# A change to a kernel

A Trainium2 kernel in raw Bass. Each change is traced through the code before it is run; then its result is given, and at the end why.

## The inputs

From the reference program:

~~~python
D_MODEL = 1024
BATCH = 1
SEQ = 2048
DEPTH = 1
DEC_BATCH = 8
DEC_SEQ = 8
PAST_LEN = 4096
PAGE_SIZE = 128
HEAD_DIM = 64
H_A = 4
H_B = 6
H_C = 6
D_A = H_A * HEAD_DIM
D_B = H_B * HEAD_DIM
D_C = H_C * HEAD_DIM
D_MIX = D_A + D_B + D_C
D_FF = 4 * D_MODEL
DILATIONS = ((128, 1), (512, 4), (2048, 16))
MAX_WINDOW = 2048
BLK = 128
MLSTM_CHUNK = 128
RMS_EPS = 1e-6
SB_BIAS_INIT = -8.0
PROJ_SIZES = (D_A, D_A, D_A, D_A, H_A, H_A, D_B, D_B, D_B, D_C, D_C, D_C)
PROJ_COLS = sum(PROJ_SIZES)
kernel_name = 'hymba_mlstm_dilated_stickbreaking_step'
_drawn_inputs = setup_inputs
def setup_inputs(seed: int = 0) -> dict:
    key = jax.random.key(seed)
    ks = jax.random.split(key, 24)
    nrm = jax.random.normal
    n_pages = PAST_LEN // PAGE_SIZE
    n_phys = (DEC_BATCH * n_pages * 5) // 4
    wb = min(MAX_WINDOW, PAST_LEN)
    page_table = jax.random.permutation(ks[9], n_phys)[:DEC_BATCH * n_pages]
    page_table = page_table.reshape(DEC_BATCH, n_pages).astype(jnp.int32)
    return {
        'x_prompt': nrm(ks[0], (BATCH, SEQ, D_MODEL), jnp.float32),
        'x_sample': nrm(ks[1], (DEC_BATCH, DEC_SEQ, D_MODEL), jnp.float32),
        'state_mlstm_c': 0.1 * nrm(ks[2], (DEPTH, DEC_BATCH, H_A, HEAD_DIM, HEAD_DIM), jnp.float32),
        'state_mlstm_n': 0.5 * nrm(ks[3], (DEPTH, DEC_BATCH, H_A, HEAD_DIM), jnp.float32),
        'state_mlstm_m': 0.5 * nrm(ks[4], (DEPTH, DEC_BATCH, H_A), jnp.float32),
        'cache_win_k': nrm(ks[5], (DEPTH, DEC_BATCH, wb, H_B, HEAD_DIM), jnp.float32),
        'cache_win_v': nrm(ks[6], (DEPTH, DEC_BATCH, wb, H_B, HEAD_DIM), jnp.float32),
        'cache_sb_k': nrm(ks[7], (DEPTH, n_phys, PAGE_SIZE, H_C, HEAD_DIM), jnp.float32),
        'cache_sb_v': nrm(ks[8], (DEPTH, n_phys, PAGE_SIZE, H_C, HEAD_DIM), jnp.float32),
        'page_table': page_table,
        'w_in': nrm(ks[10], (DEPTH, D_MODEL, PROJ_COLS), jnp.float32) * D_MODEL ** -0.5,
        'b_igate': 0.1 * nrm(ks[11], (DEPTH, H_A), jnp.float32),
        'b_fgate': 3.0 + 0.1 * nrm(ks[12], (DEPTH, H_A), jnp.float32),
        'b_sb': SB_BIAS_INIT + 0.1 * nrm(ks[21], (DEPTH, H_C), jnp.float32),
        'g_mlstm': 1.0 + 0.05 * nrm(ks[13], (DEPTH, D_A), jnp.float32),
        'w_out': nrm(ks[14], (DEPTH, D_MIX, D_MODEL), jnp.float32) * D_MIX ** -0.5,
        'g_pre_mix': 1.0 + 0.05 * nrm(ks[15], (DEPTH, D_MODEL), jnp.float32),
        'g_post_mix': 1.0 + 0.05 * nrm(ks[16], (DEPTH, D_MODEL), jnp.float32),
        'g_pre_mlp': 1.0 + 0.05 * nrm(ks[17], (DEPTH, D_MODEL), jnp.float32),
        'g_post_mlp': 1.0 + 0.05 * nrm(ks[18], (DEPTH, D_MODEL), jnp.float32),
        'w_up': nrm(ks[19], (DEPTH, D_MODEL, D_FF), jnp.float32) * D_MODEL ** -0.5,
        'w_down': nrm(ks[20], (DEPTH, D_FF, D_MODEL), jnp.float32) * D_FF ** -0.5,
    }
def setup_inputs(seed=0):
    import zlib
    import numpy as np
    out = dict(_drawn_inputs(seed))
    spreads = {}
    factors = {'b_sb': 8.0}
    for name, (base, spread) in spreads.items():
        noise = np.random.default_rng([zlib.crc32(name.encode()), seed]).standard_normal(out[name].shape)
        drawn = base * np.exp(spread * noise) if base else spread * noise
        out[name] = __import__('jax').numpy.asarray(drawn.astype(out[name].dtype))
    for name, factor in factors.items():
        out[name] = (out[name] * factor).astype(out[name].dtype)
    return out
~~~

## The kernel

This version passes the check below. Parts that the changes do not touch are left out, as marked.

~~~python
from contextlib import ExitStack
import concourse.bass as bass
from concourse import mybir
F32 = mybir.dt.float32
F32R = mybir.dt.float32r
I32 = mybir.dt.int32
ALU = mybir.AluOpType
ACT = mybir.ActivationFunctionType
AX = mybir.AxisListType
P = 128
D = 1024
KD = D // P
# ... lines 13 to 15 left out
SEQ = 2048
NT = SEQ // P
DB, DT = 8, 8
NS = DB * DT
TP = SEQ + P
FF = 4 * D
KF = FF // P
WIN = 2048
# ... lines 24 to 43 left out
    def sb(self, name, shape, dt=F32):
        return self.ctx.enter_context(self.nc.sbuf_tensor(f"{self.phase}_{name}", shape, dt))
    def ps(self, name, shape):
        return self.ctx.enter_context(self.nc.psum_tensor(f"{self.phase}_{name}", shape, F32))
    def sem(self, name):
        self.sems.append(self.nc.alloc_semaphore(f"{self.phase}_{name}"))
        return self.sems[-1]
# ... lines 51 to 53 left out
def wait_apart(eng, sem, value, passed):
    eng.wait_ge(sem, value)
    eng.sem_inc(passed, 1)
# ... lines 57 to 70 left out
        ident = m.sb("ident", [P, P])
        X = [m.sb(f"X{i}", [P, D]) for i in range(2)]
# ... lines 73 to 79 left out
        eps = m.sb("eps", [P, 1])
# ... lines 81 to 85 left out
        consts = m.sem("consts")
        x_in = [m.sem(f"x_in{i}") for i in range(2)]
        h_in = [m.sem(f"h_in{i}") for i in range(3)]
# ... lines 89 to 91 left out
        wh_ok = m.sem("wh_ok")
        wl_ok = m.sem("wl_ok")
        turned = m.sem("turned")
# ... lines 95 to 140 left out
            def weights(p, k):
                a, e = PASSES[p][0][0], PASSES[p][2][1]
                w = p * KD + k
                if w >= 2:
                    sp.wait_ge(wl_ok, w - 1)
                sp.dma_start(WS[k % 2][:, 0:e - a], A["w_in"][k * P:(k + 1) * P, a:e]).then_inc(ws_in[k % 2], 16)
# ... lines 147 to 245 left out
            def weights(p, k):
                w = p * KD + k
                n = PASSES[p][2][1] - PASSES[p][0][0]
                dve.wait_ge(wh_ok, w + 1)
                dve.scalar_tensor_tensor(out=WL[p % 2][:, k, 0:n], in0=WS[k % 2][:, 0:n], scalar=g_pre[:, k:k + 1],
                                         in1=WH[p % 2][:, k, 0:n].bitcast(F32), op0=ALU.mult, op1=ALU.subtract).then_inc(wl_ok, 1)
# ... lines 252 to 322 left out
    CH = 512
# ... lines 324 to 328 left out
    U = len(units)
# ... lines 330 to 345 left out
        ident = m.sb("ident", [P, P])
# ... lines 347 to 352 left out
        ZP = [m.ps(f"ZP{i}", [P, CH]) for i in range(NB_)]
        YP = [m.ps(f"YP{i}", [P, CH]) for i in range(2)]
        consts = m.sem("consts")
        pads = m.sem("pads")
        passed = m.sem("passed")
# ... lines 358 to 363 left out
        zc_ok = m.sem("zc_ok")
# ... lines 365 to 367 left out
        s_ok = m.sem("s_ok")
# ... lines 369 to 372 left out
        y_out = [m.sem(f"y_out{i}") for i in range(2)]
# ... lines 374 to 427 left out
            def weights(g, u):
                c, k, h, a = units[u]
                act.wait_ge(arg_ok, g * U + u + 1 + NL)
                act.wait_ge(av_ok, g * U + u - NA_ + 1 + AV0)
                act.activation(T[u % NA_][:, a:CH], ZP[u % NB_][:, a:CH], ACT.Exp, bias=bh[:, h:h + 1]).then_inc(a_ok, 1)
            def store(g, c):
                act.wait_ge(yc_ok, g * 4 + c + 3)
                act.dma_start(S["yT"][bass.ds(g + 5, 1), :, c * CH:(c + 1) * CH].rearrange("a p t -> p (a t)"), YS[c % 2][:, :]).then_inc(y_out[c % 2], 16)
# ... lines 436 to 536 left out
def dilated_prompt_phase(nc, A, S, O):
# ... lines 538 to 560 left out
        for trips, first, prev, rows, before in bodies:
# ... lines 562 to 568 left out
    with ExitStack() as ctx:
        m = Mem(nc, ctx, "pb")
        X = [m.sb(f"X{i}", [P, 3, HB // 2, P]) for i in range(4)]
# ... lines 572 to 576 left out
        OT = [m.sb(f"OT{i}", [P, OUTW]) for i in range(2)]
        nm = [m.sb(f"nm{i}", [P, HB]) for i in range(2)]
        mask = m.sb("mask", [P, 256])
        ident = m.sb("ident", [P, P])
        TP_ = m.ps("TP", [P, 2, 512])
        SP = [m.ps(f"SP{i}", [P, 3, 512]) for i in range(2)]
        consts = m.sem("consts")
        zero_ok = m.sem("zero_ok")
        passed, passed_dve, passed_pool = m.sem("passed"), m.sem("passed_dve"), m.sem("passed_pool")
        x_in = [m.sem(f"x_in{i}") for i in range(4)]
# ... lines 587 to 589 left out
        s_ok = m.sem("s_ok")
# ... lines 591 to 735 left out
def dilated_merge_phase(nc, A, S, O):
    W = NB + 2 * HB
    G0 = NA // P
    with ExitStack() as ctx:
        m = Mem(nc, ctx, "pm")
        R = [m.sb(f"R{i}", [P, 3, W]) for i in range(2)]
# ... lines 742 to 746 left out
        Y = [m.sb(f"Y{i}", [P, NB]) for i in range(2)]
        YT = [m.sb(f"YT{i}", [P, 3, P]) for i in range(2)]
        ident = m.sb("ident", [P, P])
        YP = m.ps("YP", [P, 3, P])
        consts = m.sem("consts")
        passed = m.sem("passed")
# ... lines 753 to 758 left out
        y_out = [m.sem(f"y_out{i}") for i in range(2)]
        block = ctx.enter_context(nc.Block())
        STEPS = 11
# ... lines 762 to 835 left out
    R = NS if sample else P
# ... lines 837 to 839 left out
        X = [m.sb(f"X{i}", [P, QB]) for i in range(2)]
        QT = [m.sb(f"QT{i}", [P, 2, R]) for i in range(2)]
        KZ = [m.sb(f"KZ{i}", [P, 2, 2, R]) for i in range(2)]
        bias = m.sb("bias", [P, 2 * HA])
        gm = m.sb("gm", [P, NA])
        eps = m.sb("eps", [P, 1])
        ident, tri, ones, last = (m.sb(x, [P, P]) for x in ("ident", "tri", "ones", "last"))
# ... lines 847 to 889 left out
        x_in = [m.sem(f"x_in{i}") for i in range(2)]
        passed, passed_dve = m.sem("passed"), m.sem("passed_dve")
        y_out = m.sem("y_out")
# ... lines 893 to 967 left out
            def chunk(t, s):
                if not sample:
                    wait_apart(sp, ok["done"], t + 1, passed)
                load(t, s)
# ... lines 972 to 976 left out
            def chunk(t, s):
                x, n = X[s], t + 1
                r = slice(0, R)
                def run(out, in_, func, after, name, **kw):
                    act.wait_ge(ok[after], n)
                    act.activation(out, in_, func, **kw).then_inc(ok[name], 1)
                act.wait_ge(ok["done"], t + 2)
                run(ex[r, :], nf[r, :], ACT.Exp, "nf", "ex")
                run(sp_[r, :], ex[r, :], ACT.Ln, "ex", "sp", bias=1.0)
                run(OG[r, :], x[r, OA:OA + NA], ACT.Exp, "nf", "og", scale=-1.0)
                run(EX[r, :, :], EX[r, :, :], ACT.Exp, "wx", "wex")
                act.wait_ge(ok["ngs"], n)
                for h in range(HA):
                    ins = act.activation(DD[r, h, :], AM[r, h, :], ACT.Exp, bias=ng[r, h:h + 1])
                ins.then_inc(ok["dec"], 1)
                run(EE[r, :, :], EE[r, :, :], ACT.Exp, "ee", "eex")
                run(ST[r, :, :], pA[r, :, 0:R], ACT.Copy, "st", "stc")
                run(rs[r, :], r1[r, :], ACT.Ln, "ssq", "ln", scale=1.0 / HD, bias=eps[r, :])
                run(rs[r, :], rs[r, :], ACT.Exp, "ln", "rsq", scale=-0.5)
                act.wait_ge(ok["done"], t + 3)
                cols = t * P + row0
                for c in range(2 if sample else 1):
                    act.dma_start(S["yT"][0:2, :, bass.ds(cols + c * NS, R)].rearrange("g p t -> p g t"), YT[:, :, :]).then_inc(y_out, 16)
                act.wait_ge(y_out, (t + 1) * 16 + (16 if sample else 0))
                act.sem_inc(ok["drain"], 1)
# ... lines 1002 to 1212 left out
def dilated_sample_phase(nc, A, S, O):
    PAIRS, HT_, TL = 3, 2 * DT, 10
    C = PAIRS * HT_
    with ExitStack() as ctx:
# ... lines 1217 to 1227 left out
        Z = m.sb("Z", [P, TL + 1, C])
# ... lines 1229 to 1234 left out
        ident = m.sb("ident", [P, P])
        ones = m.sb("ones", [P, P])
        KTP = [m.ps(f"KTP{i}", [P, 4, P]) for i in range(4)]
        ZP = m.ps("ZP", [P, TL, C])
        SP = m.ps("SP", [P, 512])
        YP = m.ps("YP", [P, PAIRS, HT_])
# ... lines 1241 to 1243 left out
        passed, passed_pe = m.sem("passed"), m.sem("passed_pe")
        kv_in = [m.sem(f"kv_in{i}") for i in range(2)]
        y_out = m.sem("y_out")
# ... lines 1247 to 1361 left out
            def turn(b, s):
                pe.wait_ge(kv_in[s], (b - s) * 112 + 224)
                for j in range(8):
                    pe.wait_ge(ok["kt_a" if j % 2 == 0 else "kt_v"], b * 4 + j // 2 + 1)
                    for i in range(4 if j < 7 else 2):
                        x = 4 * j + i
                        ins = pe.transpose(KTP[j % 4][:, i, :], K[s][:, x // PAIRS, x % PAIRS * P:(x % PAIRS + 1) * P], ident[:, :])
                    ins.then_inc(ok["kt_ps"], 1)
# ... lines 1370 to 1396 left out
def stick_sample_phase(nc, A, S, O):
    NP, PAIRS, HT_ = 8, 3, 2 * DT
    NG, C = PAGES // NP, PAIRS * HT_
    with ExitStack() as ctx:
# ... lines 1401 to 1414 left out
        SL = [m.sb(f"SL{i}", [P, NP + 1, C]) for i in range(2)]
        AR = m.sb("AR", [P, NP, C])
        T = [m.sb(f"T{i}", [P, NP, C]) for i in range(2)]
        SI = m.sb("SI", [P, DB, C])
# ... lines 1419 to 1421 left out
        ident = m.sb("ident", [P, P])
# ... lines 1423 to 1425 left out
        ZP = m.ps("ZP", [P, NP, C])
        AP_ = m.ps("AP", [P, NP, C])
        YP = [m.ps(f"YP{i}", [P, PAIRS, HT_]) for i in range(2)]
        consts = m.sem("consts")
        t_in = m.sem("t_in")
        passed = m.sem("passed")
# ... lines 1432 to 1443 left out
        zc_ok = m.sem("zc_ok")
# ... lines 1445 to 1447 left out
        s_ok = m.sem("s_ok")
# ... lines 1449 to 1453 left out
        y_out = m.sem("y_out")
# ... lines 1455 to 1467 left out
        def _(pool):
# ... lines 1469 to 1476 left out
            pool.affine_select(out=ntri[:, :], in_=ntri[:, :], compare_op=ALU.is_ge, fill=0.0, base=0,
                               pattern=[[-1, P]], channel_multiplier=1).then_inc(consts, 1)
            pool.wait_ge(consts, 3)
            new = maskn[:, :, :].rearrange("p b (h t) -> p b h t", h=2)
            pool.affine_select(out=new, in_=new, compare_op=ALU.is_ge, fill=NEG, base=0,
                               pattern=[[-DT, DB], [0, 2], [0, DT]], channel_multiplier=1).then_inc(consts, 1)
            pool.wait_ge(consts, 4)
            pool.affine_select(out=new, in_=new, compare_op=ALU.is_gt, fill=NEG, base=0,
                               pattern=[[DT, DB], [0, 2], [1, DT]], channel_multiplier=-1).then_inc(consts, 1)
# ... lines 1486 to 1510 left out
        def _(act):
# ... lines 1512 to 1519 left out
            def weights(n, s):
                act.wait_ge(ar_ok, n + 2)
                act.activation(T[s][:, :, :], AR[:, :, :], ACT.Exp).then_inc(a_ok, 1)
# ... lines 1523 to 1543 left out
        def _(dve):
# ... lines 1545 to 1583 left out
            def output(b, q_next):
                dve.wait_ge(av_ok, (b + 1) * NG + 2)
                for h in range(2):
                    half = slice(h * HD, (h + 1) * HD)
                    src = YP[0][half, :, h * DT:(h + 1) * DT]
# ... lines 1589 to 1594 left out
            def group(b, q, n, nxt):
# ... lines 1596 to 1604 left out
                if q == 0:
                    src = SI[:, bass.ds(b, 1), :].rearrange("p a c -> p (a c)")
                else:
                    src = SL[1 - s][:, NP, :]
# ... lines 1609 to 1664 left out
            def transpose(b, q, n, banks):
                s = q % 2
                for j in banks:
                    if j == 0:
                        pe.wait_ge(k_in[s], (b * (NG // 2) + q // 2) * (16 * NP) + 16 * NP)
                    pe.wait_ge(kt_a if j % 2 == 0 else kt_v, n * 3 + j // 2 + 1)
                    for i in range(4):
                        x = 4 * j + i
                        ins = pe.transpose(KTP[(6 * q + j) % 4][:, i, :], KP[s][:, x // PAIRS, x % PAIRS * P:(x % PAIRS + 1) * P], ident[:, :])
                    ins.then_inc(kt_ps, 1)
# ... lines 1675 to 1697 left out
def mix_out_phase(nc, A, S, O):
    with ExitStack() as ctx:
        m = Mem(nc, ctx, "p3")
        W = m.sb("W", [P, KD, D])
        g_post = m.sb("g_post", [P, D])
        g_mlp = m.sb("g_mlp", [P, KD])
        eps = m.sb("eps", [P, 1])
        ident = m.sb("ident", [P, P])
        Y = [m.sb(f"Y{i}", [P, KD, P]) for i in range(2)]
        X = [m.sb(f"X{i}", [P, D]) for i in range(2)]
# ... lines 1708 to 1710 left out
        H = [m.sb(f"H{i}", [P, KD, P]) for i in range(2)]
        sq = m.sb("sq", [P, D])
        st = [m.sb(f"st{i}", [P, 6]) for i in range(2)]
        Z = [m.ps(f"Z{i}", [P, 2, 512]) for i in range(2)]
        HP = m.ps("HP", [P, 2, 512])
        w_in = m.sem("w_in")
        consts = m.sem("consts")
        passed = m.sem("passed")
        y_in = [m.sem(f"y_in{i}") for i in range(2)]
        z_ok = m.sem("z_ok")
        sq_ok = m.sem("sq_ok")
        root_ok = m.sem("root_ok")
        rec_ok = m.sem("rec_ok")
# ... lines 1724 to 1726 left out
        turned = m.sem("turned")
# ... lines 1728 to 1737 left out
        def _(sp):
# ... lines 1739 to 1742 left out
            def load(t, s):
                cols = bass.ds(t * P, P)
# ... lines 1745 to 1752 left out
            def step(t, s, i, more=True):
                if more:
                    nxt = sp.snap((t + 2) * P) if not isinstance(t, int) else (t + 2) * P
# ... lines 1756 to 1772 left out
        def _(pool):
# ... lines 1774 to 1776 left out
            pool.memset(eps[:, :], EPS).then_inc(consts, 1)
            pool.memset(ident[:, :], 0.0).then_inc(consts, 1)
            pool.wait_ge(consts, 34)
            pool.affine_select(out=ident[:, :], in_=ident[:, :], compare_op=ALU.not_equal, fill=1.0, base=0,
                               pattern=[[-1, P]], channel_multiplier=1).then_inc(consts, 1)
        @block.scalar
        def _(act):
            act.wait_ge(consts, 35)
            def step(t, s, i):
                act.wait_ge(z_ok, t + 1)
                act.activation(sq[:, :], Z[s][:, :, :].rearrange("p a b -> p (a b)"), ACT.Square, accum_out=st[s][:, 0:1]).then_inc(sq_ok, 1)
                act.wait_ge(sq_ok, 2 * t + 1)
                act.activation(st[s][:, 1:2], st[s][:, 0:1], ACT.Sqrt, scale=1.0 / D, bias=eps[:, :]).then_inc(root_ok, 1)
                act.wait_ge(x1_ok, t + 1)
                act.activation(sq[:, :], X1[s][:, :], ACT.Square, accum_out=st[s][:, 3:4]).then_inc(sq_ok, 1)
                act.wait_ge(sq_ok, 2 * t + 2)
                act.activation(st[s][:, 4:5], st[s][:, 3:4], ACT.Sqrt, scale=1.0 / D, bias=eps[:, :]).then_inc(root_ok, 1)
            steps(act, step)
        @block.vector
        def _(dve):
            dve.sem_inc(h_ok, 1)
            dve.wait_ge(consts, 35)
            def step(t, s, i):
                dve.wait_ge(root_ok, 2 * t + 1)
                dve.reciprocal(st[s][:, 2:3], st[s][:, 1:2]).then_inc(rec_ok, 1)
                dve.wait_ge(rec_ok, 2 * t + 1)
                dve.scalar_tensor_tensor(out=V[:, :], in0=Z[s][:, :, :].rearrange("p a b -> p (a b)"), scalar=st[s][:, 2:3],
                                         in1=g_post[:, :], op0=ALU.mult, op1=ALU.mult).then_inc(v_ok, 1)
# ... lines 1805 to 1810 left out
                dve.tensor_tensor(X1[s][:, :], V[:, :], X[s][:, :], ALU.add).then_inc(x1_ok, 1)
                dve.wait_ge(root_ok, 2 * t + 2)
                dve.reciprocal(st[s][:, 5:6], st[s][:, 4:5]).then_inc(rec_ok, 1)
                dve.wait_ge(rec_ok, 2 * t + 2)
                dve.tensor_scalar(XN[s][:, :], X1[s][:, :], st[s][:, 5:6], None, ALU.mult).then_inc(xn_ok, 1)
                dve.wait_ge(turned, t + 1)
# ... lines 1817 to 1823 left out
        def _(pe):
# ... lines 1825 to 1827 left out
            def project(t, s, i):
                pe.wait_ge(y_in[s], 32 * i + 32 + (16 if isinstance(t, int) and t == NT else 0))
                pe.wait_ge(v_ok, t + 1)
                for h in range(2):
                    for k in range(KD):
                        ins = pe.matmul(Z[s][:, h, :], Y[s][:, k, :], W[:, k, h * 512:h * 512 + 512], start=(k == 0), stop=(k == KD - 1))
                ins.then_inc(z_ok, 1)
            def turn(t, s):
                pe.wait_ge(xn_ok, t + 1)
                pe.wait_ge(h_ok, t + 1)
                for k in range(KD):
                    ins = pe.transpose(HP[:, k // 4, (k % 4) * P:(k % 4 + 1) * P], XN[s][:, k * P:(k + 1) * P], ident[:, :])
                ins.then_inc(turned, 1)
            project(0, 0, 0)
            with pe.Fori(0, NT // 2 - 1) as i:
                for s in range(2):
                    project(i * 2 + s + 1, 1 - s, i + s)
                    turn(i * 2 + s, s)
            project(NT - 1, 1, NT // 2 - 1)
            turn(NT - 2, 0)
            project(NT, 0, NT // 2)
# ... lines 1849 to 1880 stand in the diff
        hh_ok = m.sem("hh_ok")
        hl_ok = m.sem("hl_ok")
        wh_ok = m.sem("wh_ok")
# ... lines 1884 to 2093 stand in the diff
        ("xh", (NT + 1, P, D)),
        ("xl", (NT + 1, P, D)),
        ("qkT", (GROUPS, P, TP)),
        ("br", (3, SEQ, NB + 2 * HB)),
        ("yT", (KD, P, TP)),
        ("x1", (TP, D)),
        ("hT", (KD, P, TP)))}
    project_phase(nc, A, S, O)
    stick_prompt_phase(nc, A, S, O)
    dilated_prompt_phase(nc, A, S, O)
    dilated_merge_phase(nc, A, S, O)
    mlstm_chunks(nc, A, S, O, False)
    mlstm_chunks(nc, A, S, O, True)
    dilated_sample_phase(nc, A, S, O)
    stick_sample_phase(nc, A, S, O)
    mix_out_phase(nc, A, S, O)
    mlp_phase(nc, A, S, O)
_INS = [("x_prompt", "x_prompt", (SEQ, D)), ("x_sample", "x_sample", (NS, D)),
        ("state_c", "state_mlstm_c", (DB, HA, HD, HD)), ("state_n", "state_mlstm_n", (DB, HA, HD)),
        ("state_m", "state_mlstm_m", (DB, HA)),
        ("cache_win_k", "cache_win_k", (DB, WIN, NB)), ("cache_win_v", "cache_win_v", (DB, WIN, NB)),
        ("cache_sb_k", "cache_sb_k", (-1, PAGE, NC)), ("cache_sb_v", "cache_sb_v", (-1, PAGE, NC)),
        ("page_table", "page_table", (DB, PAGES)),
        ("w_in", "w_in", (D, COLS)), ("b_igate", "b_igate", (HA,)), ("b_fgate", "b_fgate", (HA,)), ("b_sb", "b_sb", (HC,)),
        ("g_mlstm", "g_mlstm", (NA,)), ("w_out", "w_out", (D, D)),
        ("g_pre_mix", "g_pre_mix", (D,)), ("g_post_mix", "g_post_mix", (D,)),
        ("g_pre_mlp", "g_pre_mlp", (D,)), ("g_post_mlp", "g_post_mlp", (D,)),
# ... lines 2121 to 2133 left out
    arrays, A, O = {}, {}, {}
# ... lines 2135 to 2140 left out
    for name, shape, _ in _OUTS:
        O[name] = nc.dram_tensor(f"out_{name}", shape, F32, kind="ExternalOutput").ap()
# ... lines 2143 to 2145 left out
~~~

## The check

Each version is built for the chip and then run in the instruction-level simulator with its race detector on. The run must end, and the outputs must be finite and agree with the reference within bounds. A version can fail by a data race, a semaphore race, a deadlock, NaN or inf, wrong values, a read of memory that it has not written, or a refusal by the build. The simulator fills memory that was never written with NaN and refuses most reads of bytes that still belong to an earlier tile.

## Change 1, to the kernel above

~~~diff
--- before.py
+++ after.py
@@ -1849,32 +1849,50 @@
             turn(NT - 1, 1)
             turn(NT, 0)
 def mlp_phase(nc, A, S, O):
-    CH, NCH = 512, SEQ // 512
-    assert 2 * NCH == DB
-    RU, RD = 2, 4
+    CH = 424
+    TOKENS = SEQ + NS
+    NCH = -(-TOKENS // CH)
+    N = [min(CH, TOKENS - c * CH) for c in range(NCH)]
+    RU, RD, RS, RT = 2, 4, 3, 3
+    TQ = 4
+    STEPS = 2 * KF
+    NEXT = 40
+    def tiles(c):
+        out, t = [], c * CH
+        while t < min(c * CH + CH, SEQ):
+            rows = min(P, c * CH + N[c] - t, SEQ - t)
+            out.append((t - c * CH, rows, O["y_prompt"][t:t + rows, :]))
+            t += rows
+        if c == NCH - 1:
+            out.append((SEQ - c * CH, NS, O["y_sample"][:, :]))
+        return out
+    assert all(len(tiles(c)) == TQ for c in range(NCH))
     with ExitStack() as ctx:
         m = Mem(nc, ctx, "p4")
         g_post = m.sb("g_post", [P, D])
         eps = m.sb("eps", [P, 1])
+        ident = m.sb("ident", [P, P])
         WU = [m.sb(f"WU{i}", [P, KD, P]) for i in range(RU)]
         WUH = [m.sb(f"WUH{i}", [P, KD, P], F32R) for i in range(RU)]
         WUL = [m.sb(f"WUL{i}", [P, KD, P], F32R) for i in range(RU)]
-        WD = [m.sb(f"WD{i}", [P, CH]) for i in range(RD)]
-        H = m.sb("H", [P, KD, CH])
+        WD = m.sb("WD", [P, RD, 512])
+        WDH = [m.sb(f"WDH{i}", [P, 512], F32R) for i in range(RS)]
+        WDL = [m.sb(f"WDL{i}", [P, 512], F32R) for i in range(RS)]
+        HZ = m.sb("HZ", [P, KD, CH])
         HI = m.sb("HI", [P, KD, CH], F32R)
         LO = m.sb("LO", [P, KD, CH], F32R)
-        U = m.sb("U", [P, KF, CH])
-        Z = [m.sb(f"Z{i}", [P, D]) for i in range(4)]
-        X = [m.sb(f"X{i}", [P, D]) for i in range(4)]
-        sq = m.sb("sq", [P, 512])
-        st = [m.sb(f"st{i}", [P, 5]) for i in range(4)]
-        UP = [m.ps(f"UP{i}", [P, CH]) for i in range(4)]
-        ZP = [m.ps(f"ZP{i}", [P, 512]) for i in range(4)]
+        UH = m.sb("UH", [P, KF, CH], F32R)
+        UL = m.sb("UL", [P, KF, CH], F32R)
+        R = [m.sb(f"R{i}", [P, CH]) for i in range(RT)]
+        X = m.sb("X", [P, D])
+        Y = m.sb("Y", [P, D])
+        st = [m.sb(f"st{i}", [P, 3]) for i in range(2)]
+        PS = [m.ps(f"PS{i}", [P, 2, 512]) for i in range(4)]
         consts = m.sem("consts")
-        passed = m.sem("passed")
         moved = m.sem("moved")
         wu_in = [m.sem(f"wu_in{i}") for i in range(RU)]
         wd_in = [m.sem(f"wd_in{i}") for i in range(RD)]
+        h0_in = [m.sem(f"h0_in{i}") for i in range(KD // 2)]
         h_in = m.sem("h_in")
         x_in = m.sem("x_in")
         g_in = m.sem("g_in")
@@ -1884,210 +1902,314 @@
         wl_ok = m.sem("wl_ok")
         dh_ok = m.sem("dh_ok")
         dl_ok = m.sem("dl_ok")
+        up_ok = m.sem("up_ok")
         r_ok = m.sem("r_ok")
-        up_ok = m.sem("up_ok")
-        u_ok = m.sem("u_ok")
-        dn_step = m.sem("dn_step")
-        zsq_ok = m.sem("zsq_ok")
-        zc_ok = m.sem("zc_ok")
-        sum_ok = m.sem("sum_ok")
+        s_ok = m.sem("s_ok")
+        uh_ok = m.sem("uh_ok")
+        ul_ok = m.sem("ul_ok")
+        dn_ok = m.sem("dn_ok")
+        za_ok = m.sem("za_ok")
+        zv_ok = m.sem("zv_ok")
+        turned = m.sem("turned")
+        sq_ok = m.sem("sq_ok")
         root_ok = m.sem("root_ok")
         rec_ok = m.sem("rec_ok")
         zn_ok = m.sem("zn_ok")
         y_ok = m.sem("y_ok")
         y_out = m.sem("y_out")
-        y_free = m.sem("y_free")
         block = ctx.enter_context(nc.Block())
+        def bank(c, i):
+            return PS[2 * (c % 2) + i // 2][:, i % 2, :]
+        def turned_tile(c, q):
+            return PS[(2 * (c % 2) + q) % 4] if c == NCH - 1 else PS[2 * (c % 2) + q % 2]
+        def x_tile(c, q):
+            if c < NCH - 1 or q == 0:
+                return X[:, :]
+            if q < 3:
+                return WU[q - 1][:, :, :].rearrange("p k n -> p (k n)")
+            return WD[:, 0:2, :].rearrange("p a n -> p (a n)")
         @block.sync
         def _(sp):
-            def up(c, f, slot, used):
-                sp.wait_ge(used, c * KF + f + 1)
-                sp.dma_start(WU[slot][:, :, :], A["w_up"][:, bass.ds(f * P, P)].rearrange("(k p) n -> p k n", p=P)).then_inc(wu_in[slot], 16)
-            def down(c, h, f, slot):
-                sp.wait_ge(dl_ok, (c * 2 + h) * KF + f + 1)
-                sp.dma_start(WD[slot][:, :], A["w_down"][bass.ds(f * P, P), bass.ds(h * 512, 512)]).then_inc(wd_in[slot], 16)
-            def chunk(c, used):
-                with sp.Fori(0, KF // RU) as j:
-                    for q in range(RU):
-                        up(c, j * RU + q, q, used)
-                for h in range(2):
-                    with sp.Fori(0, KF // RD) as j:
-                        for q in range(RD):
-                            down(c, h, j * RD + q, q)
-            with sp.Fori(0, NCH) as c:
-                chunk(c, wl_ok)
-            chunk(NCH, up_ok)
+            def up(c, f):
+                u = c * KF + f
+                if u >= RU:
+                    sp.wait_ge(wl_ok, u + 1 - RU)
+                sp.dma_start(WU[u % RU][:, :, :], A["w_up"][:, f * P:(f + 1) * P].rearrange("(k p) n -> p k n", p=P)).then_inc(wu_in[u % RU], 16)
+            def down(c, j):
+                g, (h, f) = c * STEPS + j, divmod(j, KF)
+                if g >= RD:
+                    sp.wait_ge(dl_ok, g + 1 - RD)
+                sp.dma_start(WD[:, g % RD, :], A["w_down"][f * P:(f + 1) * P, h * 512:h * 512 + 512]).then_inc(wd_in[g % RD], 16)
+            def load_h(c, k, n, landed):
+                sp.dma_start(HZ[:, k:k + n, 0:N[c]], S["hT"][k:k + n, :, c * CH:c * CH + N[c]].rearrange("g p t -> p g t")).then_inc(landed, 16)
+            def load_x(c, q):
+                off, rows, _ = tiles(c)[q]
+                sp.dma_start(x_tile(c, q)[0:rows, :], S["x1"][c * CH + off:c * CH + off + rows, :]).then_inc(x_in, 16)
+            def store(c, q):
+                _, rows, dst = tiles(c)[q]
+                sp.wait_ge(y_ok, c * TQ + q + 1)
+                sp.dma_start(dst, x_tile(c, q)[0:rows, :]).then_inc(y_out, 16)
+            for k in range(0, KD, 2):
+                load_h(0, k, 2, h0_in[k // 2])
+                if k < 2 * RU:
+                    up(0, k // 2)
+            for c in range(NCH):
+                for f in range(KF):
+                    if f >= RU:
+                        up(c, f)
+                    if c and f >= 2 and (f - 2) % 3 == 0:
+                        q = (f - 2) // 3
+                        if 1 <= q <= TQ:
+                            store(c - 1, q - 1)
+                        if q < TQ:
+                            if (c - 1) * TQ + q:
+                                sp.wait_ge(y_out, 16 * ((c - 1) * TQ + q))
+                            load_x(c - 1, q)
+                    if f == 16 and c + 1 < NCH:
+                        sp.wait_ge(hl_ok, (c + 1) * KD)
+                        if c:
+                            sp.wait_ge(turned, c * TQ)
+                        load_h(c + 1, 0, KD, h_in)
+                    if f == 27:
+                        for j in range(RD):
+                            down(c, j)
+                for j in range(STEPS):
+                    if j + RD < STEPS:
+                        down(c, j + RD)
+                    if j == NEXT and c + 1 < NCH:
+                        up(c + 1, 0)
+                        up(c + 1, 1)
+                    if j == NEXT and c + 1 == NCH:
+                        sp.wait_ge(y_out, 16 * c * TQ)
+                        load_x(c, 0)
+                        sp.wait_ge(wl_ok, NCH * KF)
+                        load_x(c, 1)
+                        load_x(c, 2)
+            sp.wait_ge(dl_ok, NCH * STEPS)
+            load_x(NCH - 1, TQ - 1)
+            for q in range(TQ):
+                store(NCH - 1, q)
+            sp.wait_ge(y_out, 16 * NCH * TQ)
         @block.gpsimd
         def _(pool):
             pool.memset(eps[:, :], EPS).then_inc(consts, 1)
-            for q in range(RU):
-                pool.sem_inc(up_ok, 1)
-            pool.sem_inc(dn_step, RD)
-            with pool.Fori(0, NCH) as c:
-                with pool.Fori(0, KF // RU) as j:
-                    for q in range(RU):
-                        wait_apart(pool, wu_in[q], (c * (KF // RU) + j) * 16 + 16, passed)
-                        wait_apart(pool, up_ok, c * KF + j * RU + q + 1, passed)
-                        pool.tensor_copy(WUH[q][:, :, :], WU[q][:, :, :]).then_inc(wh_ok, 1)
+            pool.memset(ident[:, :], 0.0).then_inc(consts, 1)
+            pool.wait_ge(consts, 2)
+            pool.affine_select(out=ident[:, :], in_=ident[:, :], compare_op=ALU.not_equal, fill=1.0, base=0,
+                               pattern=[[-1, P]], channel_multiplier=1).then_inc(consts, 1)
+            def weights(c, f):
+                u = c * KF + f
+                pool.wait_ge(wu_in[u % RU], (u // RU + 1) * 16)
+                if u >= RU:
+                    pool.wait_ge(up_ok, u + 1 - RU)
+                pool.tensor_copy(WUH[u % RU][:, :, :], WU[u % RU][:, :, :]).then_inc(wh_ok, 1)
+            def hidden(c, f):
+                u = c * KF + f
+                pool.wait_ge(s_ok, u + 1)
+                pool.tensor_copy(UH[:, f, 0:N[c]], R[u % RT][:, 0:N[c]]).then_inc(uh_ok, 1)
+            for f in range(RU):
+                weights(0, f)
+            for c in range(NCH):
+                for f in range(KF):
+                    if f + RU < KF:
+                        weights(c, f + RU)
+                    hidden(c, f)
+                if c + 1 < NCH:
+                    for f in range(RU):
+                        weights(c + 1, f)
         @block.scalar
         def _(act):
-            act.sem_inc(y_free, 1)
-            act.sem_inc(r_ok, 4)
-            act.sem_inc(zsq_ok, 4)
             act.dma_start(g_post[:, :], row_bcast(A["g_post_mlp"], P)).then_inc(g_in, 16)
-            act.wait_ge(consts, 1)
-            def load_h(c, n):
-                act.wait_ge(hl_ok, c * (KD // 2))
-                act.dma_start(H[:, :, 0:n], S["hT"][:, :, bass.ds(c * CH, n)].rearrange("g p t -> p g t")).then_inc(h_in, 16)
-            def move(b, j):
-                rows = (WIN - DT) // (KF // RD)
+            act.wait_ge(consts, 3)
+            def move(i):
+                b, j = divmod(i, 8)
+                rows = (WIN - DT) // 8
                 for dst, src in (("s_wk", "cache_win_k"), ("s_wv", "cache_win_v")):
-                    to = O[dst][bass.ds(b, 1), bass.ds(j * rows, rows), :].rearrange("b (a w) c -> (b a) (w c)", w=5)
-                    of = A[src][bass.ds(b, 1), bass.ds(j * rows + DT, rows), :].rearrange("b (a w) c -> (b a) (w c)", w=5)
+                    to = O[dst][b:b + 1, j * rows:(j + 1) * rows, :].rearrange("b (a w) c -> (b a) (w c)", w=5)
+                    of = A[src][b:b + 1, j * rows + DT:(j + 1) * rows + DT, :].rearrange("b (a w) c -> (b a) (w c)", w=5)
                     act.dma_start(to, of).then_inc(moved, 16)
-            def high_h(c, n):
-                act.wait_ge(h_in, c * 16 + 16)
-                for k in range(0, KD, 2):
-                    act.activation(HI[:, k:k + 2, 0:n], H[:, k:k + 2, 0:n], ACT.Copy).then_inc(hh_ok, 1)
-            def load_x(c, tiles):
-                for q in range(tiles):
-                    act.dma_start(X[q][:, :], S["x1"][bass.ds(c * CH + q * P, P), :]).then_inc(x_in, 16)
-            def chunk(c, tiles, n, nxt, dst, rows):
-                with act.Fori(0, KF // 4) as j:
-                    for q in range(4):
-                        f = j * 4 + q
-                        u = U[:, bass.ds(f, 1), 0:n].rearrange("p a n -> p (a n)")
-                        wait_apart(act, up_ok, c * KF + f + 1 + RU, passed)
-                        act.activation(u, UP[q][:, 0:n], ACT.Relu).then_inc(r_ok, 1)
-                        wait_apart(act, r_ok, c * KF + f + 1 + 4, passed)
-                        act.activation(u, u, ACT.Square).then_inc(u_ok, 1)
-                if nxt:
-                    load_h(c + 1, nxt[1])
-                wait_apart(act, up_ok, c * KF + KF + RU, passed)
-                wait_apart(act, u_ok, c * KF + KF, passed)
-                for h in range(2):
-                    with act.Fori(0, KF // RD) as j:
-                        if n == CH:
-                            move(c * 2 + h, j)
-                        for q in range(RD):
-                            wait_apart(act, dn_step, (c * 2 + h) * KF + j * RD + q + 1, passed)
-                            wait_apart(act, wd_in[q], ((c * 2 + h) * (KF // RD) + j) * 16 + 16, passed)
-                            u = U[:, bass.ds(j * RD + q, 1), 0:n].rearrange("p a n -> p (a n)")
-                            act.activation(HI[:, q, 0:n], u, ACT.Copy)
-                            act.activation(HI[:, RD + q, :], WD[q][:, :], ACT.Copy).then_inc(dh_ok, 1)
-                    for q in range(tiles):
-                        act.wait_ge(dn_step, (c * 2 + h + 1) * KF + RD)
-                        act.wait_ge(zsq_ok, c * 8 + h * tiles + q + 4)
-                        act.activation(sq[:, :], ZP[q][:, :], ACT.Square, accum_out=st[q][:, h:h + 1]).then_inc(zsq_ok, 1)
-                if nxt and nxt[1] == CH:
-                    high_h(c + 1, nxt[1])
-                for q in range(tiles):
-                    act.wait_ge(sum_ok, c * 4 + q + 1)
-                    act.activation(st[q][:, 3:4], st[q][:, 2:3], ACT.Sqrt, scale=1.0 / D, bias=eps[:, :]).then_inc(root_ok, 1)
-                for q in range(tiles):
-                    act.wait_ge(y_ok, c * 4 + q + 1)
-                    act.dma_start(dst(c, q), Z[q][0:rows, :]).then_inc(y_out, 16)
-                if nxt:
-                    load_x(c + 1, nxt[0])
-                act.wait_ge(y_out, c * 64 + 16 * tiles)
-                act.sem_inc(y_free, 1)
-            to_prompt = lambda c, q: O["y_prompt"][bass.ds(c * CH + q * P, P), :]
-            act.dma_start(H[:, :, :], S["hT"][:, :, 0:CH].rearrange("g p t -> p g t")).then_inc(h_in, 16)
-            load_x(0, 4)
-            high_h(0, CH)
-            with act.Fori(0, NCH - 1) as c:
-                chunk(c, 4, CH, (4, CH), to_prompt, P)
-            chunk(NCH - 1, 4, CH, (1, P), to_prompt, P)
-            chunk(NCH, 1, P, None, lambda c, q: O["y_sample"][:, :], NS)
-            act.wait_ge(moved, 16 * 2 * DB * (KF // RD))
+            def high_h(c, k):
+                if c:
+                    act.wait_ge(h_in, 16 * c)
+                    act.wait_ge(up_ok, c * KF)
+                else:
+                    act.wait_ge(h0_in[k // 2], 16)
+                act.activation(HI[:, k, 0:N[c]], HZ[:, k, 0:N[c]], ACT.Copy).then_inc(hh_ok, 1)
+            def hidden(c, f):
+                u = c * KF + f
+                r = R[u % RT][:, 0:N[c]]
+                act.wait_ge(up_ok, u + 1)
+                if u >= RT:
+                    act.wait_ge(ul_ok, u + 1 - RT)
+                act.activation(r, bank(c, f % 4)[:, 0:N[c]], ACT.Relu).then_inc(r_ok, 1)
+                act.wait_ge(r_ok, u + 1)
+                act.activation(r, r, ACT.Square).then_inc(s_ok, 1)
+            def high_down(c, j):
+                g = c * STEPS + j
+                act.wait_ge(wd_in[g % RD], (g // RD + 1) * 16)
+                if g >= RS:
+                    act.wait_ge(dn_ok, g + 1 - RS)
+                act.activation(WDH[g % RS][:, :], WD[:, g % RD, :], ACT.Copy).then_inc(dh_ok, 1)
+            def evict(c, h):
+                act.wait_ge(dn_ok, c * STEPS + (h + 1) * KF)
+                if h == 0 and c + 1 < NCH:
+                    act.wait_ge(hl_ok, (c + 2) * KD)
+                for i in (0, 2):
+                    act.activation(HZ[:, 4 * h + i, 0:N[c]], bank(c + 1 - h, i)[:, 0:N[c]], ACT.Copy).then_inc(za_ok, 1)
+            def square(c, q):
+                t = c * TQ + q
+                rows = tiles(c)[q][1]
+                act.wait_ge(turned, t + 1)
+                if t:
+                    act.wait_ge(y_ok, t)
+                act.activation(Y[0:rows, :], turned_tile(c, q)[0:rows, :, :].rearrange("p a b -> p (a b)"), ACT.Square,
+                               accum_out=st[t % 2][0:rows, 0:1]).then_inc(sq_ok, 1)
+                act.wait_ge(sq_ok, t + 1)
+                act.activation(st[t % 2][0:rows, 1:2], st[t % 2][0:rows, 0:1], ACT.Sqrt, scale=1.0 / D,
+                               bias=eps[0:rows, :]).then_inc(root_ok, 1)
+            for k in range(KD):
+                high_h(0, k)
+            moves = 0
+            for c in range(NCH):
+                for f in range(KF):
+                    hidden(c, f)
+                    if c and f >= 3 and (f - 3) % 3 == 0 and (f - 3) // 3 < TQ:
+                        square(c - 1, (f - 3) // 3)
+                    if f == 28:
+                        for j in range(RS):
+                            high_down(c, j)
+                for j in range(STEPS):
+                    if j == KF:
+                        evict(c, 0)
+                    if j + RS < STEPS:
+                        high_down(c, j + RS)
+                    if j < 2 * KD and j % 2 and c + 1 < NCH:
+                        high_h(c + 1, j // 2)
+                    if j % 4 == 2 and moves < 8 * DB:
+                        move(moves)
+                        moves += 1
+                evict(c, 1)
+            for q in range(TQ):
+                square(NCH - 1, q)
+            assert moves == 8 * DB
+            act.wait_ge(moved, 16 * 2 * 8 * DB)
         @block.vector
         def _(dve):
-            dve.sem_inc(wl_ok, RU)
-            dve.sem_inc(dl_ok, RD)
-            dve.sem_inc(zc_ok, 4)
+            def low_h(c, k):
+                dve.wait_ge(hh_ok, c * KD + k + 1)
+                dve.tensor_tensor(LO[:, k, 0:N[c]], HZ[:, k, 0:N[c]], HI[:, k, 0:N[c]].bitcast(F32), ALU.subtract).then_inc(hl_ok, 1)
+            def weights(c, f):
+                u = c * KF + f
+                dve.wait_ge(wh_ok, u + 1)
+                dve.tensor_tensor(WUL[u % RU][:, :, :], WU[u % RU][:, :, :], WUH[u % RU][:, :, :].bitcast(F32), ALU.subtract).then_inc(wl_ok, 1)
+            def hidden(c, f):
+                u = c * KF + f
+                dve.wait_ge(uh_ok, u + 1)
+                dve.tensor_tensor(UL[:, f, 0:N[c]], R[u % RT][:, 0:N[c]], UH[:, f, 0:N[c]].bitcast(F32), ALU.subtract).then_inc(ul_ok, 1)
+            def low_down(c, j):
+                g = c * STEPS + j
+                dve.wait_ge(dh_ok, g + 1)
+                dve.tensor_tensor(WDL[g % RS][:, :], WD[:, g % RD, :], WDH[g % RS][:, :].bitcast(F32), ALU.subtract).then_inc(dl_ok, 1)
+            def evict(c, h):
+                dve.wait_ge(dn_ok, c * STEPS + (h + 1) * KF)
+                for i in (1, 3):
+                    dve.tensor_copy(HZ[:, 4 * h + i, 0:N[c]], bank(c + 1 - h, i)[:, 0:N[c]]).then_inc(zv_ok, 1)
+            def finish(c, q):
+                t = c * TQ + q
+                rows = tiles(c)[q][1]
+                s = st[t % 2]
+                dve.wait_ge(root_ok, t + 1)
+                dve.reciprocal(s[0:rows, 2:3], s[0:rows, 1:2]).then_inc(rec_ok, 1)
+                dve.wait_ge(rec_ok, t + 1)
+                dve.scalar_tensor_tensor(out=Y[0:rows, :], in0=turned_tile(c, q)[0:rows, :, :].rearrange("p a b -> p (a b)"), scalar=s[0:rows, 2:3],
+                                         in1=g_post[0:rows, :], op0=ALU.mult, op1=ALU.mult).then_inc(zn_ok, 1)
+                dve.wait_ge(zn_ok, t + 1)
+                dve.wait_ge(x_in, 16 * (t + 1) if c < NCH - 1 else 16 * NCH * TQ)
+                dve.tensor_tensor(x_tile(c, q)[0:rows, :], Y[0:rows, :], x_tile(c, q)[0:rows, :], ALU.add).then_inc(y_ok, 1)
+            for k in range(KD):
+                low_h(0, k)
+                if k == 1:
+                    weights(0, 0)
+            weights(0, 1)
             dve.wait_ge(g_in, 16)
-            def split_h(c, n):
-                for k in range(0, KD, 2):
-                    dve.wait_ge(hh_ok, c * (KD // 2) + k // 2 + 1)
-                    dve.tensor_tensor(LO[:, k:k + 2, 0:n], H[:, k:k + 2, 0:n], HI[:, k:k + 2, 0:n].bitcast(F32), ALU.subtract).then_inc(hl_ok, 1)
-            def split_up(c, f, q):
-                dve.wait_ge(wh_ok, c * KF + f + 1)
-                dve.tensor_tensor(WUL[q][:, :, :], WU[q][:, :, :], WUH[q][:, :, :].bitcast(F32), ALU.subtract).then_inc(wl_ok, 1)
-            def start(c, n):
-                split_h(c, n)
-                for q in range(RU):
-                    split_up(c, q, q)
-            def chunk(c, n, tiles, nxt):
-                if n == CH:
-                    with dve.Fori(1, KF // RU) as j:
-                        for q in range(RU):
-                            split_up(c, j * RU + q, q)
-                wait_apart(dve, y_free, c + 1, passed)
-                for h in range(2):
-                    with dve.Fori(0, KF // RD) as j:
-                        for q in range(RD):
-                            wait_apart(dve, dh_ok, (c * 2 + h) * KF + j * RD + q + 1, passed)
-                            u = U[:, bass.ds(j * RD + q, 1), 0:n].rearrange("p a n -> p (a n)")
-                            dve.tensor_tensor(LO[:, q, 0:n], u, HI[:, q, 0:n].bitcast(F32), ALU.subtract)
-                            dve.tensor_tensor(LO[:, RD + q, :], WD[q][:, :], HI[:, RD + q, :].bitcast(F32), ALU.subtract).then_inc(dl_ok, 1)
-                    for q in range(tiles):
-                        dve.wait_ge(zsq_ok, c * 8 + h * tiles + q + 1 + 4)
-                        dve.tensor_copy(Z[q][:, h * 512:h * 512 + 512], ZP[q][:, :]).then_inc(zc_ok, 1)
-                if nxt:
-                    start(c + 1, CH)
-                dve.wait_ge(x_in, c * 64 + 16 * tiles)
-                dve.wait_ge(zc_ok, c * 8 + 2 * tiles + 4)
-                for q in range(tiles):
-                    dve.tensor_tensor(st[q][:, 2:3], st[q][:, 0:1], st[q][:, 1:2], ALU.add).then_inc(sum_ok, 1)
-                for q in range(tiles):
-                    n4 = c * 4 + q + 1
-                    dve.wait_ge(root_ok, n4)
-                    dve.reciprocal(st[q][:, 4:5], st[q][:, 3:4]).then_inc(rec_ok, 1)
-                    dve.wait_ge(rec_ok, n4)
-                    dve.scalar_tensor_tensor(out=Z[q][:, :], in0=Z[q][:, :], scalar=st[q][:, 4:5],
-                                             in1=g_post[:, :], op0=ALU.mult, op1=ALU.mult).then_inc(zn_ok, 1)
-                    dve.wait_ge(zn_ok, n4)
-                    dve.tensor_tensor(Z[q][:, :], Z[q][:, :], X[q][:, :], ALU.add).then_inc(y_ok, 1)
-            start(0, CH)
-            with dve.Fori(0, NCH - 1) as c:
-                chunk(c, CH, 4, CH)
-            chunk(NCH - 1, CH, 4, None)
-            chunk(NCH, P, 1, None)
+            for c in range(NCH):
+                for f in range(KF):
+                    if f + RU < KF:
+                        weights(c, f + RU)
+                    hidden(c, f)
+                    if c and f >= 3 and (f - 3) % 3 == 0 and (f - 3) // 3 < TQ:
+                        finish(c - 1, (f - 3) // 3)
+                    if f == 28:
+                        for j in range(RS):
+                            low_down(c, j)
+                for j in range(STEPS):
+                    if j == KF:
+                        evict(c, 0)
+                    if j + RS < STEPS:
+                        low_down(c, j + RS)
+                    if j < 2 * KD and j % 2 and c + 1 < NCH:
+                        low_h(c + 1, j // 2)
+                    if j == NEXT + 16 and c + 1 < NCH:
+                        for f in range(RU):
+                            weights(c + 1, f)
+                evict(c, 1)
+            for q in range(TQ):
+                finish(NCH - 1, q)
         @block.tensor
         def _(pe):
             def product(out, hi, lo, rhi, rlo, first, last):
                 pe.matmul(out, hi, rhi, start=first, stop=False)
                 pe.matmul(out, hi, rlo, start=False, stop=False)
                 return pe.matmul(out, lo, rhi, start=False, stop=last)
-            def chunk(c, n, tiles):
-                with pe.Fori(0, KF // 4) as j:
-                    for q in range(4):
-                        w = q % RU
-                        pe.wait_ge(r_ok, c * KF + j * 4 + q + 1)
-                        if n == CH:
-                            pe.wait_ge(hl_ok, c * (KD // 2) + KD // 2)
-                            pe.wait_ge(wl_ok, c * KF + j * 4 + q + 1 + RU)
-                        else:
-                            pe.wait_ge(h_in, c * 16 + 16)
-                            pe.wait_ge(wu_in[w], (c * (KF // RU) + j * (4 // RU) + q // RU) * 16 + 16)
-                        for k in range(KD):
-                            if n == CH:
-                                ins = product(UP[q][:, 0:n], WUH[w][:, k, :], WUL[w][:, k, :], HI[:, k, 0:n], LO[:, k, 0:n], k == 0, k == KD - 1)
-                            else:
-                                ins = pe.matmul(UP[q][:, 0:n], WU[w][:, k, :], H[:, k, 0:n], start=(k == 0), stop=(k == KD - 1))
-                        ins.then_inc(up_ok, 1)
-                for h in range(2):
-                    pe.wait_ge(zc_ok, c * 8 + h * tiles + 4)
-                    for f in range(KF):
-                        pe.wait_ge(dl_ok, (c * 2 + h) * KF + f + 1 + RD)
-                        s = f % RD
-                        for q in range(tiles):
-                            rows = slice(q * P, q * P + P)
-                            ins = product(ZP[q][:, :], HI[:, s, rows], LO[:, s, rows], HI[:, RD + s, :], LO[:, RD + s, :], f == 0, f == KF - 1)
-                        ins.then_inc(dn_step, 1)
-            with pe.Fori(0, NCH) as c:
-                chunk(c, CH, 4)
-            chunk(NCH, P, 1)
+            def up(c, f):
+                u = c * KF + f
+                pe.wait_ge(wl_ok, u + 1)
+                if f >= 4:
+                    pe.wait_ge(r_ok, u - 3)
+                elif c:
+                    pe.wait_ge(za_ok, (c - 1) * 4 + 2)
+                    pe.wait_ge(zv_ok, (c - 1) * 4 + 2)
+                for k in range(KD):
+                    if f == 0:
+                        pe.wait_ge(hl_ok, c * KD + k + 1)
+                    ins = product(bank(c, f % 4)[:, 0:N[c]], WUH[u % RU][:, k, :], WUL[u % RU][:, k, :], HI[:, k, 0:N[c]], LO[:, k, 0:N[c]],
+                                  k == 0, k == KD - 1)
+                ins.then_inc(up_ok, 1)
+            def down(c, j):
+                g, (h, f) = c * STEPS + j, divmod(j, KF)
+                if h == 0:
+                    pe.wait_ge(ul_ok, c * KF + f + 1)
+                pe.wait_ge(dl_ok, g + 1)
+                if j == 0 and c:
+                    pe.wait_ge(zn_ok, c * TQ)
+                if j == KF:
+                    pe.wait_ge(r_ok, (c + 1) * KF)
+                for i in range(4):
+                    cols = slice(i * P, i * P + P)
+                    ins = product(bank(c + 1 - h, i)[:, 0:N[c]], WDH[g % RS][:, cols], WDL[g % RS][:, cols], UH[:, f, 0:N[c]], UL[:, f, 0:N[c]],
+                                  f == 0, f == KF - 1)
+                ins.then_inc(dn_ok, 1)
+            def turn(c, q):
+                off, rows, _ = tiles(c)[q]
+                t = c * TQ + q
+                pe.wait_ge(za_ok, c * 4 + 4)
+                pe.wait_ge(zv_ok, c * 4 + 4)
+                if c < NCH - 1 and q >= 2:
+                    pe.wait_ge(zn_ok, t - 1)
+                out = turned_tile(c, q)
+                for k in range(KD):
+                    ins = pe.transpose(out[0:rows, k // 4, (k % 4) * P:(k % 4 + 1) * P], HZ[:, k, off:off + rows], ident[:, :])
+                ins.then_inc(turned, 1)
+            pe.wait_ge(consts, 3)
+            for c in range(NCH):
+                for f in range(KF):
+                    up(c, f)
+                    if c and f >= 1 and (f - 1) % 3 == 0 and (f - 1) // 3 < TQ:
+                        turn(c - 1, (f - 1) // 3)
+                for j in range(STEPS):
+                    down(c, j)
+            for q in range(TQ):
+                turn(NCH - 1, q)
 def build(nc, A, O):
     S = {name: nc.dram_tensor(f"scratch_{name}", shape, F32).ap() for name, shape in (
         ("nat", (TP, NATC)),
~~~

### Trace

1. The diff, in order.
 - Sizes: CH 512→424, TOKENS 2112, NCH 5, TQ 4, and the new `tiles`.
 - Buffers: Z, four X, sq, H and U go. HZ, UH, UL, R, WDH, WDL, X, Y, ident and a merged WD arrive. PS is four two-bank tiles.
 - Semaphores: h0_in, s_ok, uh_ok, ul_ok, dn_ok, za_ok, zv_ok, turned and sq_ok arrive; `passed`, dn_step, zsq_ok, zc_ok, sum_ok, u_ok and y_free go.
 - All five engine streams are rewritten and unrolled. The down product is now transposed (features on partitions) and turned back through PE.

2. Shapes. N = 424 four times, then 2112-1696 = 416. `tiles(0)` gives 128, 128, 128, 40. `tiles(4)` gives 128, 128, 96, then the sample at offset 2048-1696 = 352 with 64 rows, ending at 416. Each has four, so the assert holds. x1 rows for the sample are 2048..2111 of TP = 2176. All in bounds.

3. SBUF bytes per partition.
 - g_post 4096, eps 4, ident 512: 4612.
 - WU, WUH, WUL 24576: 29188. WD 8192: 37380. WDH, WDL 12288: 49668.
 - HZ, HI, LO at 13568 each: 90372. UH, UL at 54272 each: 198916.
 - R 5088: 204004. X, Y 8192: 212196. st 24: 212220.
 
 The Trainium skill's SBUF page gives about 208 KiB usable on trn2, about 212,800 bytes, so about 600 remain. Rounding the three small tiles to 32 bytes adds 68. It fits, narrowly; any small builder-owned constants are not shown. PSUM is 4 × 2 = 8 banks, exactly all.

4. Bank reuse. Up(c) uses set c%2. Down h=0 uses `bank(c + 1 - h, i)`, the other set; h=1 uses set c%2.
 - Up(1,0) reuses set 1 after down(0,h=0). It waits za_ok ≥ 2 and zv_ok ≥ 2, the h=0 evictions by ACT (i=0,2) and DVE (i=1,3). Closed.
 - Down(c,32) reuses up's banks; `pe.wait_ge(r_ok, (c + 1) * KF)` means every Relu has read.
 - Turn(0,0) in chunk 1 writes PS[0], set 0; za_ok and zv_ok ≥ 4 cover h=1. Turn(0,2) reuses PS[0] and waits zn_ok ≥ 1, the last reader of tile 0.
 - Down(1,0) on set 0 waits zn_ok ≥ 4.
 - Last chunk: turns use PS[0..3] after za_ok, zv_ok ≥ 20.
 
 ACT squares a tile before DVE reads it (root_ok), so the two do not share a bank. Each accumulation group owns a bank, with start on its first product only.

5. HZ has three lives: hT input, evicted z, transpose source. Could load_h(c+1) overwrite z not yet turned? At f=16 SP waits hl_ok (c+1)*8 and turned c*4; for c=1 that is 16 and 4, covering turns of chunk 0. Could evict(c,0) overwrite unsplit input? ACT waits hl_ok (c+2)*8. DVE issued its own low_h at j ≤ 15, and each had waited hh_ok, so ACT's reads precede; DVE's evict at j=32 waits `dn_ok`, from PE products that had waited `dl_ok` of low_down instructions issued after those low_h. For c=4, dn_ok at 288 comes from a PE product after turn(3,*), and the tensor-engine page states that matmuls complete in program order. Ordered.

6. HI and LO. high_h(c+1) waits `up_ok, c*KF` with the new chunk number: 32 for chunk 1, all ups finished. LO follows through hh_ok. Up(1,0) waits hl_ok 9..16, one per k. Closed.

7. Weight rings.
 - WUH slot u%2 waits up_ok u-1, hence product u-2. WU reload waits wl_ok u-1. wu_in for u=159 is (79+1)*16 = 1280, matching 80 loads into slot 1.
 - WD slot g%4 waits dl_ok g-3; wd_in uses g//4+1. WDH slot g%3 waits dn_ok g-2, product g-3. Final g=319 asks dn_ok 317, that is, product 316, the same slot.
 - R slot u%3: Relu waits ul_ok u-2, after both pool and DVE have read.
 - UH rewritten in chunk c: s_ok → up_ok of chunk c, issued after every down of c-1.

8. Deadlock, chunk 1 around the tails. SP at f=5 issues up(1,5), then blocks in store(0,0) for y_ok 1. DVE reaches finish(0,0) after weights(1,5) and hidden(1,3). Weights(1,5) needs the load already issued and up_ok through f=3, which PE can reach. finish needs x_in 16 from load_x at f=2 and a square on ACT after hidden(1,3); turn(0,0) follows up(1,1). No cycle. At f=8 the store needs finish(0,1), after weights(1,8), issued just before it. At f=14, weights(1,14) likewise. At j=56 DVE waits for pool's weights(c+1), whose load SP issues at j=40 after down 44, needing dl_ok through local j=40, already given. Start-up: SP loads h and up for f=0,1 with no waits, so DVE's weights(0,0) at k=1 is served.

9. Shared DMA semaphores. The DMA page warns about two transfers sharing a semaphore. Through chunk 3, load_x waits the prior y_out, so x_in has one load in flight; y_out likewise. In chunk 4 several loads share x_in, but finish waits the total, 320. load_x(4,0) first waits y_out 256, so no earlier wait can be met by it. First input loads have separate h0_in. moved is waited only at 2048: 64 moves × 2 × 16. Moves are 16 per chunk, reaching 64 after four chunks; rows 255 = 51*5.

10. Reused X storage in the last chunk: WU[0], WU[1] after wl_ok 160; WD[:,0:2] after dl_ok 320. Both counts imply that pool or ACT read earlier. Y and st: square t waits y_ok t, so finish t-1 is over. Accumulator to Sqrt, reciprocal to scale and scale to add each wait (sq_ok, rec_ok, zn_ok).

11. Operands and values. Pool touches only SBUF. DVE has one PSUM input in the normalisation. Products are ≤ 424 columns. WDH columns i*128 of half h land in HZ block 4h+i, and turn writes block k at column k*128, the natural order. out rows 40, 96 and 64 match the lhsT width. Only written rows are read. The sample now takes the same three-term split as the prompt, so precision stays in the prompt's class.

12. Weighing. No unordered access or cycle stands. The riskiest new access is HZ being reloaded while it held z, closed by `sp.wait_ge(turned, c * TQ)`. The residual risk is the narrow SBUF margin against allocations not printed. The forecast is that it passes.

Verdict before the run: it passes the check (chance of passing: 80 in 100).

### Result

The version passed the check. It also gave the right result on a Trainium2 chip.

## Why change 1 passed

A near version failed with a semaphore race:

~~~text
SemaphoreRace: Activation (I-20271) waits for semaphore $108 p4_h_in >= 16, which can be met by SP (I-18412) (incremented it to 16) and also by SP (I-18417) (incremented it to 64): on hardware the wait may pass after either.
~~~

From that version to this one:

~~~diff
--- before.py
+++ after.py
@@ -1893,4 +1893,5 @@
         wu_in = [m.sem(f"wu_in{i}") for i in range(RU)]
         wd_in = [m.sem(f"wd_in{i}") for i in range(RD)]
+        h0_in = [m.sem(f"h0_in{i}") for i in range(KD // 2)]
         h_in = m.sem("h_in")
         x_in = m.sem("x_in")
@@ -1940,6 +1941,6 @@
                     sp.wait_ge(dl_ok, g + 1 - RD)
                 sp.dma_start(WD[:, g % RD, :], A["w_down"][f * P:(f + 1) * P, h * 512:h * 512 + 512]).then_inc(wd_in[g % RD], 16)
-            def load_h(c, k, n):
-                sp.dma_start(HZ[:, k:k + n, 0:N[c]], S["hT"][k:k + n, :, c * CH:c * CH + N[c]].rearrange("g p t -> p g t")).then_inc(h_in, 16)
+            def load_h(c, k, n, landed):
+                sp.dma_start(HZ[:, k:k + n, 0:N[c]], S["hT"][k:k + n, :, c * CH:c * CH + N[c]].rearrange("g p t -> p g t")).then_inc(landed, 16)
             def load_x(c, q):
                 off, rows, _ = tiles(c)[q]
@@ -1950,5 +1951,5 @@
                 sp.dma_start(dst, x_tile(c, q)[0:rows, :]).then_inc(y_out, 16)
             for k in range(0, KD, 2):
-                load_h(0, k, 2)
+                load_h(0, k, 2, h0_in[k // 2])
                 if k < 2 * RU:
                     up(0, k // 2)
@@ -1969,5 +1970,5 @@
                         if c:
                             sp.wait_ge(turned, c * TQ)
-                        load_h(c + 1, 0, KD)
+                        load_h(c + 1, 0, KD, h_in)
                     if f == 27:
                         for j in range(RD):
@@ -2029,7 +2030,9 @@
                     act.dma_start(to, of).then_inc(moved, 16)
             def high_h(c, k):
-                act.wait_ge(h_in, 16 * (k // 2 + 1) if c == 0 else 16 * (KD // 2 + c))
                 if c:
+                    act.wait_ge(h_in, 16 * c)
                     act.wait_ge(up_ok, c * KF)
+                else:
+                    act.wait_ge(h0_in[k // 2], 16)
                 act.activation(HI[:, k, 0:N[c]], HZ[:, k, 0:N[c]], ACT.Copy).then_inc(hh_ok, 1)
             def hidden(c, f):
~~~

The place that could most easily break is the start-up of `HZ`. SP issues four loads for chunk 0 with no wait between them, and ACT wants to split each pair of blocks as it lands. Each load now raises its own semaphore, `load_h(0, k, 2, h0_in[k // 2])`, and ACT waits `act.wait_ge(h0_in[k // 2], 16)`, so only the load it needs can meet that wait.

In the near version all four raised `h_in`, and ACT waited `16 * (k // 2 + 1)`. The message reports the first of these, `>= 16`, as one that the increment to 16 and also the increment to 64 can meet. Four loads of 16 make 64, so the second instruction is likely the fourth load. The deciding rule is in the message and on the Trainium skill's DMA page: transfers in flight on one semaphore can fill each other's count, so a partial count does not identify a landed transfer.

`h_in` remains for later chunks, where one load is in flight at a time. `load_h(c + 1, 0, KD, h_in)` follows `sp.wait_ge(hl_ok, (c + 1) * KD)`; for c ≥ 1 that count requires the split of chunk c, whose `high_h` had already waited for `16 * c`. For c = 0 no earlier `h_in` load exists.

The trace in hindsight. The forecast was right. Step 9 decided it on the point the near version shows: "First input loads have separate h0_in". It did not count the later `h_in` loads; their order follows from the `hl_ok` wait quoted in step 5. Step 12 named the `HZ` reload as the riskiest access, a different place from the near fault. The recounts agree: 212220 bytes in step 3, `wu_in` 1280 in step 7, `x_in` 320 and `moved` 2048 in step 9. The result settles the doubt left in steps 3 and 12 about allocations not printed: the build accepted the narrow margin.

To carry over. When a change splits one load into several DMAs issued without waits so that a consumer can start early, check that each partial wait has its own semaphore. Where a semaphore is kept for later loads and a wait on it takes less than the total of the loads in flight, check that each load is issued only after the wait on the previous one, or the previous one's own increment, is known to have passed.
